# A change to a kernel

A Trainium2 kernel in raw Bass. Each change is traced through the code before it is run; then its result is given, and at the end why.

## The inputs

From the reference program:

~~~python
D_MODEL = 1024
BATCH = 1
SEQ = 256
DEPTH = 1
MEM_LEN = 256
MEM_HEADS = 4
MEM_HEAD_DIM = D_MODEL // MEM_HEADS
A_HEADS = 8
A_HEAD_DIM = 64
A_WIDTH = A_HEADS * A_HEAD_DIM
MOBA_BLOCK = 256
MOBA_TOPK = 3
B_HEADS = 4
B_QK_DIM = 64
B_V_DIM = 2 * B_QK_DIM
B_QK_WIDTH = B_HEADS * 2 * B_QK_DIM
B_WIDTH = B_HEADS * B_V_DIM
MIX_WIDTH = A_WIDTH + B_WIDTH
IN_WIDTH = 3 * A_WIDTH + 2 * B_QK_WIDTH + B_WIDTH
IN_SPLITS = [A_WIDTH, 2 * A_WIDTH, 3 * A_WIDTH, 3 * A_WIDTH + B_QK_WIDTH, 3 * A_WIDTH + 2 * B_QK_WIDTH]
N_ATT_HEADS = A_HEADS + B_HEADS
REL_BUCKETS = 32
REL_MAX_DIST = 128
D_FF = -(-8 * D_MODEL // (3 * 256)) * 256
Q_BLOCK = 128
EPS = 1e-6
NEG_INF = -1e30
DEPTH_2 = 2
HEAD_DIM = 64
ATTN_Q_HEADS = 8
ATTN_KV_HEADS = 2
ATTN_GROUP = ATTN_Q_HEADS // ATTN_KV_HEADS
WINDOW = 128
ATTN_BLOCK = 128
ROPE_THETA = 10000.0
ATTN_WIDTH = ATTN_Q_HEADS * HEAD_DIM
KV_WIDTH = ATTN_KV_HEADS * HEAD_DIM
CONV_WIDTH = D_MODEL // 2
SHORT_CONV_K = 3
GLA_HEADS = 4
def setup_inputs(seed=0):
    out = dict(first_inputs(seed))
    for name, value in second_inputs(seed + 1).items():
        if name != "x":
            out[name + "_2"] = value
    return out
def setup_inputs(seed=0):
    import zlib
    import numpy as np
    out = dict(_drawn_inputs(seed))
    spreads = {}
    factors = {'moba_out_g': 3.037,
     'diff_subln_g': 3.437,
     'cross_norm_g': 8.0,
     'mem_norm_g': 8.0,
     'ffn_norm_g': 3.022,
     'ffn_conv_b_2': 3.083,
     'ple_norm_2': 5.677,
     'hy_q_norm_2': 8.0,
     'hy_k_norm_2': 8.0,
     'gla_gate_bias_2': 2.961,
     'gla_o_norm_2': 3.019,
     'hy_sinks_2': 6.493}
    for name, (base, spread) in spreads.items():
        noise = np.random.default_rng([zlib.crc32(name.encode()), seed]).standard_normal(out[name].shape)
        drawn = base * np.exp(spread * noise) if base else spread * noise
        out[name] = __import__('jax').numpy.asarray(drawn.astype(out[name].dtype))
    for name, factor in factors.items():
        out[name] = (out[name] * factor).astype(out[name].dtype)
    return out
~~~

## The kernel

This version passes the check below. Parts that the changes do not touch are left out, as marked.

~~~python
from contextlib import ExitStack
import math
import numpy as np
import concourse.bass as bass
from concourse import mybir
F32 = mybir.dt.float32
F32R = mybir.dt.float32r
I32 = mybir.dt.int32
U8 = mybir.dt.uint8
ALU = mybir.AluOpType
ACT = mybir.ActivationFunctionType
AX_X = mybir.AxisListType.X
P = 128
T = 256
TT = T // P
DM = 1024
KT = DM // P
FF = 2816
FT = FF // P
U = 3
CHUNK = 16 * P
# ... lines 22 to 26 left out
N_DIST = 384
N_BUCKETS = 32
SKEW = 16
PIECES = (4, 2)
STILL_MATMULS = 6
ATT_HEADS = 12
# ... lines 33 to 38 stand in the diff
          ("ffn_norm_g", 8), ("final_norm_g", 8), ("mix_norm_2", 16), ("ffn_norm_2", 16), ("ple_norm_2", 16),
          ("gla_o_norm_2", 2), ("gla_gate_bias_2", 4), ("hy_conv_w_2", 12), ("hy_q_norm_2", 1), ("hy_k_norm_2", 1)]
PCOL = {}
_n = 0
for _name, _rows in PARAMS:
    PCOL[_name] = _n
    _n += _rows
N_PARAM = _n
CONV_COL = N_PARAM
N_CONV = 2 * 3 * 2 * FT
CONVB_COL = CONV_COL + N_CONV
# ... lines 50 to 55 left out
FIRST, COUNT, FIRST_OUT = {}, {}, {}
_c = _o = 0
for _name, _k, _outputs in PHASES:
    FIRST[_name], COUNT[_name], FIRST_OUT[_name] = _c, _k, _o
# ... lines 60 to 62 left out
DISTANCE = 112
FURTHER_COLS = DISTANCE // 4
W_SLOT = CHUNK + P
# ... lines 66 to 81 left out
class Counts:
    def __init__(self, engine):
        self.engine, self.taken, self.sent = engine, {}, {}
        self.per_turn = {}
    def next(self, sem, events=1):
        self.taken[sem] = self.taken.get(sem, 0) + events
        return self.taken[sem]
    def one(self, sem):
        self.sent[sem] = self.sent.get(sem, 0) + 1
        return 1
# ... lines 92 to 120 left out
def program(nc, io, out):
    with ExitStack() as stack:
        place = {"at": (nc.sbuf_base + 31) // 32 * 32}
        def at(name, offset, shape, dtype=F32):
            return nc.alloc_sbuf_tensor_at(name, [P] + shape, dtype, offset=offset)
# ... lines 126 to 132 left out
        w_hi = sb("w_hi", [U, W_SLOT], F32R)
        w_lo = sb("w_lo", [U, W_SLOT], F32R)
        x = sb("x", [KT, T])
        ROOM = 512
        A_AT = place["at"]
# ... lines 138 to 157 left out
        GLA = parts_at("gla_both", A_AT + DISTANCE)
# ... lines 159 to 166 left out
        rstd = sb("rstd", [T])
# ... lines 168 to 193 left out
        H = place["at"]
        H_SIZE = 52 * 1024 + 256
        TR = H + H_SIZE
        TR_SIZE = 17 * 1024 + 512
        assert TR + TR_SIZE <= nc.sbuf_usable_end, (TR + TR_SIZE, nc.sbuf_usable_end)
        KB = 1024
# ... lines 200 to 210 left out
        mem_k = tuple(tiles_at(name, TR + DISTANCE + offset * KB, KT) for name, offset in (("mem_k_hi", 8), ("mem_k_lo", 0)))
# ... lines 212 to 262 left out
        rope_n = at("rope_n", TR + 16 * KB, [T])
        rope_r = at("rope_r", TR + 12 * KB, [2, T])
# ... lines 265 to 267 left out
        gla_g = at("gla_g", H + 38 * KB, [4, T])
        level_mask_f = at("level_mask_f", H + 38 * KB, [(len(LEVELS) + 1) * P])
        gla_e = at("gla_e", H + 42 * KB, [4, T])
        gla_w = [at("gla_w0", H + 46 * KB, [4, T]), at("gla_w1", TR + 8 * KB, [4, T])]
        gla_lr = at("gla_lr", H + 50 * KB, [T])
        gla_o = at("gla_o", TR, [8, T])
# ... lines 274 to 281 stand in the diff
        D = [d_banks[:, i, :] for i in range(4)] + [g_banks[:, U, :]]
        UP = [[g_banks[:, 2 - 2 * u + other, :] for other in range(2)] for u in range(2)]
        STAT = 4
        bias_dram = nc.dram_tensor("bias_dram", (SKEW, ATT_HEADS * N_DIST), F32, kind="Internal").ap()
        def sem(name):
            return stack.enter_context(nc.semaphore(name))
        loaded = [sem(f"loaded{i}") for i in range(U)]
        hi_done, lo_done = sem("hi_done"), sem("lo_done")
        piece_loaded = [sem(f"piece_loaded{i}") for i in range(4)]
        piece_hi, piece_lo, got_table = sem("piece_hi"), sem("piece_lo"), sem("got_table")
        chunk_done, evicted = sem("chunk_done"), sem("evicted")
        full_dve, full_act = sem("full_dve"), sem("full_act")
        att_full, att_drained = sem("att_full"), sem("att_drained")
        drained_dve, drained_act = sem("drained_dve"), sem("drained_act")
        x_ready, x_gated = sem("x_ready"), sem("x_gated")
        x_hi_done, x_split = sem("x_hi_done"), sem("x_split")
        sq_done, sq_total, sq_for_pe, att_squared = sem("sq_done"), sem("sq_total"), sem("sq_for_pe"), sem("att_squared")
        mean_done, rough_done = sem("mean_done"), sem("rough_done")
        max_done, exp_done, probs_done = sem("max_done"), sem("exp_done"), sem("probs_done")
        mixed_ready = sem("mixed_ready")
        bank_hi = sem("bank_hi")
        lam_dots_done, lam_exp_done = sem("lam_dots_done"), sem("lam_exp_done")
        act_done, tap_done, conv_done = sem("act_done"), sem("tap_done"), sem("conv_done")
        hid_done, hid_hi_done, hid_split = sem("hid_done"), sem("hid_hi_done"), sem("hid_split")
# ... lines 306 to 311 stand in the diff
                             "gla_scores_done", "silu_done"))
        got_x = [sem(f"got_x{i}") for i in range(KT // 2)]
        got_const, got_par, got_conv, got_mem, got_bias, got_small, got_rope, got_p, got_gla, got_swap, got_kswap = (sem(s) for s in (
            "got_const", "got_par", "got_conv", "got_mem", "got_bias", "got_small", "got_rope", "got_p", "got_gla", "got_swap", "got_kswap"))
        still_ready = sem("still_ready")
        half_done, half_evicted = sem("half_done"), sem("half_evicted")
        hy_eps_done, conv_tapped, x_gained = sem("hy_eps_done"), sem("conv_tapped"), sem("x_gained")
        bias_stored, masked_row, out_stored = sem("bias_stored"), sem("masked_row"), sem("out_stored")
        cleared = sem("cleared")
        act_own, dve_own, pool_own = sem("act_own"), sem("dve_own"), sem("pool_own")
        def pcol(name, i=0):
            if not isinstance(name, str):
                return name[:, i:i + 1]
            c = PCOL[name] + i
            return par[:, c:c + 1]
        def weights_of(part, c, slot, cols=slice(0, CHUNK)):
            at_col = start_col(c)
            return part[:, slot, at_col + cols.start:at_col + cols.stop]
# ... lines 330 to 335 left out
        def flat(ap):
            return ap.rearrange("p a t -> p (a t)")
# ... lines 338 to 357 left out
        SQUARES = [sq_sum[:], sq[:, 0, :], sq[:, 1, :], newton[:]]
# ... lines 359 to 366 left out
        def _(sp):
            count = Counts(sp)
            def load(c, slot):
                if reused(c):
                    sp.wait_ge(lo_done, c - (U - 1))
                sp.dma_start(raw[:, slot, :], io["weights"][bass.ds(c, 1)].rearrange("o p c -> p (o c)")).then_inc(loaded[slot], 16)
            def swap_quarters(tiles):
                for i in range(4):
                    there, here = i * 32, (i ^ 1) * 32
                    sp.dma_start(hy_swap[there:there + 32, tiles, :], hy_qk[here:here + 32, tiles, :]).then_inc(got_swap, 16)
            def stream(first, last):
                count.each(last - first, lambda i, im: load(i + first, (im + first) % U))
            sp.dma_start(par[:, 0:N_PARAM], io["par"][:, 0:N_PARAM]).then_inc(got_par, 16)
            for i in range(PIECES[0]):
                landed = loaded[0] if i == PIECES[0] - 1 else piece_loaded[i]
                sp.dma_start(raw[:, 0, piece(0, i)], io["weights"][0][:, piece(0, i)]).then_inc(landed, 16)
            sp.dma_start(onehot[0:N_BUCKETS + 1, :], io["onehot"]).then_inc(got_table, 16)
            sp.dma_start(table[0:N_BUCKETS, :], io["rel_bias_table"]).then_inc(got_table, 16)
            for i in range(PIECES[1]):
                landed = loaded[1] if i == PIECES[1] - 1 else piece_loaded[PIECES[0] - 1 + i]
                sp.dma_start(raw[:, 1, piece(1, i)], io["weights"][1][:, piece(1, i)]).then_inc(landed, 16)
            load(2, 2)
            sp.dma_start(const[:], io["const"]).then_inc(got_const, 16)
            lambdas = io["diff_lambda"].rearrange("l a b -> (l a b)").partition_broadcast(P)
            sp.dma_start(lam_in[:].rearrange("p a b -> p (a b)"), lambdas).then_inc(got_small, 16)
            sp.dma_start(sinks[:], io["hy_sinks_2"].rearrange("l h -> (l h)").partition_broadcast(P)).then_inc(got_small, 16)
            for c in range(3, 5):
                load(c, c % U)
            sp.dma_start(mem_t[:], io["mem_t"]).then_inc(got_mem, 16)
            sp.wait_ge(drained_act, 1)
            copies = bias_rows[0:ATT_HEADS, :].unsqueeze(1).broadcast_to([ATT_HEADS, SKEW, N_DIST])
            sp.dma_start(bias_dram.rearrange("s (h c) -> h s c", h=ATT_HEADS), copies).then_inc(bias_stored, 16)
            load(5, 5 % U)
            load(6, 6 % U)
            sp.wait_ge(bias_stored, 16)
            width = ATT_HEADS * N_DIST
            step = P // SKEW
            for r in (0, 4, 1, 5, 2, 6, 3, 7):
                skewed = bass.AP(bias_dram.tensor, P - 1 - r, [[width - step, SKEW], [N_DIST, ATT_HEADS], [1, 2 * P]])
                sp.dma_start(bias_tab[r:P:step], skewed).then_inc(got_bias, 16)
            stream(7, FIRST["up0"] + U)
            sp.dma_start(par[:, CONV_COL:N_PCOLS], io["par"][:, CONV_COL:N_PCOLS]).then_inc(got_conv, 16)
            sp.dma_start(rope_i[:], io["positions_2"].rearrange("b s -> (b s)").partition_broadcast(P)).then_inc(got_rope, 16)
            stream(FIRST["up0"] + U, FIRST["hy_in"] + 7)
            sp.wait_ge(evicted, FIRST_OUT["hy_in"] + 2)
            swap_quarters(slice(0, 4))
            sp.wait_ge(qk_gained, 1)
            swap_quarters(slice(4, 5))
            for c in (7, 8):
                load(FIRST["hy_in"] + c, (FIRST["hy_in"] + c) % U)
            sp.wait_ge(qk_rotated, 1)
            for i in range(2):
                sp.dma_start(hy_kswap[(1 - i) * 64:(2 - i) * 64, :], hy_qk[i * 64:(i + 1) * 64, 4, :]).then_inc(got_kswap, 16)
            stream(FIRST["hy_in"] + 9, FIRST["ffn1"] + FT)
# ... lines 421 to 427 stand in the diff
            stream(FIRST["ffn2"] + FT, CHUNKS)
            parts = [slice(0, 2), slice(2, 4), slice(4, 6), slice(6, 7), slice(7, 8)]
            for i, part in enumerate(parts):
                sp.wait_ge(x_gated, len(parts) + i + 1)
                sp.dma_start(out[:, part, :], x[:, part, :]).then_inc(out_stored, 16)
            sp.wait_ge(out_stored, 16 * len(parts))
        @block.tensor
        def _(pe):
# ... lines 436 to 438 left out
            def acquire(b):
                if b in free_at:
                    pe.wait_ge(*free_at[b])
            def fill(b, last, full, drained):
                if last is not None:
                    last.then_inc(full, 1)
                due[drained] = due.get(drained, 0) + 1
                free_at[b] = (drained, due[drained])
                return free_at[b]
            def mm(out, lhsT, rhs, start=True, stop=True):
                return pe.matmul(out, lhsT, rhs, start=start, stop=stop, skip_group_check=True)
            def turn(out, src, n=P):
                return pe.transpose(out, src, ident[0:n, 0:n])
            def chunk(name, j, jm, moving, fresh=False, between=None, at_k=None, order=range(KT), in_d=None):
                c, n = j + FIRST[name], j + FIRST_OUT[name]
                slot, bank = (FIRST[name] + jm) % U, G[(FIRST_OUT[name] + jm) % U]
                pieces = PIECES[c] if isinstance(c, int) and c < len(PIECES) else 1
                if pieces == 1:
                    pe.wait_ge(lo_done, c + 1)
                if in_d is not None:
                    bank = D[in_d]
                    acquire(in_d)
                    free_at[in_d] = (evicted, n + 1)
                elif reused(n):
                    pe.wait_ge(evicted, n - (U - 1))
                for k in order:
                    if pieces > 1 and k == KT - KT // pieces:
                        pe.wait_ge(lo_done, c + 1)
                    elif pieces > 1 and k % (KT // pieces) == 0:
                        pe.wait_ge(piece_lo, piece_count(c, k // (KT // pieces)))
                    if k == at_k:
                        between()
                    if fresh:
                        pe.wait_ge(x_split, count.next(x_split))
                    for f in range(2):
                        cols = slice(k * 2 * P + f * P, k * 2 * P + (f + 1) * P)
                        to = bank[:, f * T:(f + 1) * T]
                        mm(to, weights_of(w_hi, c, slot, cols), moving[0][:, k, :], k == order[0] and f == 0, False)
                        mm(to, weights_of(w_hi, c, slot, cols), moving[1][:, k, :], False, False)
                        last = mm(to, weights_of(w_lo, c, slot, cols), moving[0][:, k, :], False, k == order[-1])
                last.then_inc(chunk_done, 1)
# ... lines 480 to 537 left out
            def norm_sum(squares=SQUARES, bank=STAT):
                pe.wait_ge(sq_total, count.next(sq_total))
                acquire(bank)
                fill(bank, mm(D[bank][:, 0:T], ones, squares[0][:, 0:T]), full_dve, mean_done)
            def gated_chunk(j, jm):
                fresh, second = (isinstance(j, int) and j == i for i in range(2))
                chunk("up0", j, jm, X0, fresh, between=norm_sum, at_k=KT // 2 if second else None)
            def outputs(name, moving):
                def body(j, jm):
                    early = isinstance(j, int)
# ... lines 548 to 581 left out
            def weigh_values(heads, values, place_of, per_bank, probs, probs_t, full=full_act, drained=drained_act):
                turned = {}
                for step in range(heads // 2 + 1):
# ... lines 585 to 591 left out
                    if step >= 1:
                        pair = (2 * step - 2, 2 * step - 1)
# ... lines 594 to 693 left out
            def conv_ffn(layer, moving):
                name = f"ffn{layer}"
                assert (FIRST_OUT[name] - 1) % U == 0
                def up(p, u):
                    place = up_place(p, u)
                    slot = (FIRST[name] + (place if isinstance(p, int) else u - LAG)) % U
                    early, c = isinstance(p, int) and p == 0, place + FIRST[name]
# ... lines 701 to 726 left out
                def body(p, _):
                    early = isinstance(p, int)
# ... lines 729 to 753 left out
            def sums_and_values():
                fill(3, query_sums(1), full_dve, mean_done)
                pe.wait_ge(evicted, FIRST_OUT["hy_in"] + 3)
# ... lines 757 to 759 left out
                hy_v_turned.extend(fill(1, last, full_act, drained_act))
# ... lines 761 to 773 left out
            for j in range(COUNT["hy_out"]):
                chunk("hy_out", j, j % U, HO, fresh=j == 0, order=(4, 5, 0, 1, 2, 3, 6, 7) if j == 0 else range(KT), in_d=j)
            def embedding(layer, moving):
                pe.wait_ge(p_split, count.next(p_split))
                c = FIRST[f"proj{layer}"]
                chunk_k(c, c % U, (p_hi, p_lo), 0, True, True, False)
                for b in range(4):
                    fill(b, None, None, drained_dve)
                for j in range(COUNT[f"gate{layer}"] - 1):
                    chunk(f"gate{layer}", j, j % U, moving, fresh=j == 0, between=norm_sum, at_k=6 if j == 0 else None)
# ... lines 784 to 820 stand in the diff
            def gla_level(i):
                if i == 0:
                    pe.wait_ge(evicted, FIRST_OUT["gla_in"] + 4)
                else:
                    pe.wait_ge(level_ready, count.next(level_ready))
                for t in range(TT):
                    b = (2 * i + t) % 4
                    cols = slice(t * P, (t + 1) * P)
                    acquire(b)
# ... lines 830 to 835 left out
                    fill(b, last, full_dve, drained_dve)
# ... lines 837 to 843 left out
            pe.wait_ge(evicted, FIRST_OUT["gla_in"] + 8)
            pe.wait_ge(gla_scores_done, count.next(gla_scores_done))
            for b in range(4):
# ... lines 847 to 853 left out
                fill(b, last, full_act, drained_act)
# ... lines 855 to 868 left out
        def _(act):
            count = Counts(act)
            count.per_turn = {s: 16 for s in loaded}
            def fn(out, in_, func=ACT.Copy, **kw):
                return act.activation(out, in_, func, **kw)
# ... lines 874 to 880 left out
            def ahead(name, j, jm):
                split_hi(j + (FIRST[name] + AHEAD), (FIRST[name] + jm + AHEAD) % U)
# ... lines 883 to 886 left out
            def hi_parts(moving, first, src, gains=None):
                for f in range(len(src)):
                    scale = {} if gains is None else {"scale": gains[f]}
# ... lines 890 to 951 left out
            def piece_to_hi(c, i):
# ... lines 953 to 957 left out
                fn(weights_of(w_hi, c, c, piece(c, i)), raw[:, c, piece(c, i)]).then_inc(hi_done if last else piece_hi, 1)
# ... lines 959 to 970 left out
            for j in range(1, W_IN_Q):
                if j > 1:
                    ahead("w_in", j, j % U)
                if j == 1:
                    act.wait_ge(lam_dots_done, count.next(lam_dots_done))
                    fn(lam_exp[:], lam_dot[:], ACT.Exp).then_inc(lam_exp_done, 1)
# ... lines 977 to 998 left out
            def pair_hi(name, j, to):
                act.wait_ge(chunk_done, FIRST[name] + j + 1)
                fn(flat(to[:, 2 * j:2 * j + 2, :]), G[(FIRST_OUT[name] + j) % U][:]).then_inc(bank_hi, 1)
            act.wait_ge(chunk_done, COUNT["w_in"])
            act.wait_ge(mixed_ready, count.next(mixed_ready))
            hi_parts(OUT, 0, [att_a[:, f, :] for f in range(4)], [pcol("moba_out_g", f) for f in range(4)])
            ahead("w_ck", 1, 1)
            pair_hi("w_ck", 0, mem_k[0])
            pair_hi("w_ck", 1, mem_k[0])
            ahead("w_ck", 2, 2)
            rough_rstd(2 * T)
            rough_rstd(2 * T, sq[:, 0, :], sq[:, 1, :], preload=False)
# ... lines 1011 to 1019 stand in the diff
            pair_hi("w_cq", 1, q_mem[0])
            for j in range(2, COUNT["w_cq"]):
                ahead("w_cq", j, j % U)
                pair_hi("w_cq", j, q_mem[0])
            ahead("w_cv", 0, 0)
            act.wait_ge(max_done, count.next(max_done))
            for m in range(8):
                last = fn(scores_mem[:, m, :], scores_mem[:, m, :], ACT.Exp, bias=neg_max[:, 0, m:m + 1],
                          scale=q_scale[:, m // 4:m // 4 + 1], accum_out=row_sum[:, 0, m:m + 1])
            last.then_inc(exp_done, 1)
            def value_hi(j):
                act.wait_ge(chunk_done, FIRST["w_cv"] + j + 1)
                for t in range(TT):
                    fn(mem_v[0][:, t, (j - 1) * 2 * P:(j + 1) * 2 * P], G[(j - 1 + t + FIRST_OUT["w_cv"]) % U][:],
                       scale=rstd_mem_tok[:, t:t + 1]).then_inc(bank_hi, 1)
# ... lines 1035 to 1038 left out
            for step in range(5):
                if step < 4:
                    act.wait_ge(full_act, count.next(full_act))
                    fn(probs_m[0][:, step, :], D[step % 2][:]).then_inc(bank_hi, 1)
                if step == 1:
                    value_hi(3)
                if step >= 1:
                    h = step - 1
                    act.wait_ge(full_act, count.next(full_act))
                    hi_parts(CO, 2 * h, [D[2 + h % 2][:, d * T:(d + 1) * T] for d in range(2)])
            residual("w_co", X0, "ffn_norm_g")
            def hidden_hi(j, jm, ring):
                act.wait_ge(hid_done, count.next(hid_done))
                fn(tile_at(hid_hi, j), ring[:, jm % U, :]).then_inc(hid_hi_done, 1)
# ... lines 1053 to 1058 left out
            def rope_tables():
                act.wait_ge(angles_done, 1)
                fn(sin_t[:], rope_r[:, 0, :], ACT.Sin)
                fn(cos_t[:], rope_r[:, 1, :], ACT.Sin).then_inc(rope_done, 1)
            def gated_body(j, jm):
                early = isinstance(j, int)
# ... lines 1065 to 1070 left out
                act.wait_ge(evicted, j + (FIRST_OUT["up0"] + 1))
# ... lines 1072 to 1082 left out
            def queries_and_keys(i):
                act.wait_ge(chunk_done, FIRST["hy_in"] + i + 1)
                bank = G[(FIRST_OUT["hy_in"] + i) % U]
                tiles = slice(2 * i, min(2 * i + 2, 5))
# ... lines 1087 to 1109 left out
            for t, cols in ((1, slice(P, 3 * P)), (0, slice(0, P))):
                act.wait_ge(max_done, count.next(max_done))
                fn(hy_sink[:, t, :], hy_sink[:, t, :], ACT.Exp).then_inc(sink_done, 1)
                for m in range(8):
                    last = fn(hy_scores[:, m, cols], hy_scores[:, m, cols], ACT.Exp, bias=neg_max[:, t, m:m + 1],
                              scale=hy_qscale[:, t, m:m + 1], accum_out=row_sum[:, t, m:m + 1])
# ... lines 1116 to 1143 left out
            def conv_ffn(layer, ple_moving):
# ... lines 1145 to 1150 left out
                def outer_taps(p, u):
                    act.wait_ge(evicted, p * 2 + (FIRST_OUT[name] + u + 1))
                    for f in range(2):
                        fn(conv_out[:, f, u, :], conv_in[:, u, f, 2:2 + T], ACT.Identity,
                           scale=column(CONV_COL, (2, 3), f, p * 2 + u), bias=column(CONVB_COL, (0, 1), f, p * 2 + u))
# ... lines 1156 to 1158 left out
                def gelu():
                    act.wait_ge(conv_done, count.next(conv_done))
                    fn(flat(conv_gelu), flat(conv_out[:, 0, :, :]), ACT.Gelu).then_inc(act_done, 1)
                def hidden_hi(p):
                    act.wait_ge(hid_done, count.next(hid_done))
                    fn(two_tiles_at(hid_hi, p), flat(conv_hid)).then_inc(hid_hi_done, 1)
# ... lines 1165 to 1195 left out
                fn(flat(p_hi), flat(p_in)).then_inc(p_hi_done, 1)
                for i in range(LAG):
                    c = FIRST[name] + COUNT[name] + i
                    split_hi(c, c % U)
                prep(x_ready, ple_moving, "ple_norm_2", (layer - 1) * KT)
                ahead(f"proj{layer}", 0, 0)
                gate = f"gate{layer}"
                ahead(gate, 0, 0)
                rough_rstd()
                act.preload_act_table(ACT.Sigmoid)
                for j in range(COUNT[gate] - 1):
                    act.wait_ge(evicted, out_count(gate, j))
                    fn(flat(ple_sig[:, j % 2, :, :]), flat(ple_z[:, j % 2, :, :]), ACT.Sigmoid).then_inc(act_done, 1)
# ... lines 1209 to 1215 stand in the diff
                for f in range(2):
                    if f == 0:
                        act.wait_ge(half_evicted, count.next(half_evicted))
                    else:
                        act.wait_ge(evicted, out_count(gate, 3))
                    fn(ple_sig[:, 1, f, :], ple_z[:, 1, f, :], ACT.Sigmoid).then_inc(act_done, 1)
                    if layer == 1:
                        act.wait_ge(x_gated, count.next(x_gated))
                        hi_parts(GLA, 6 + f, [x[:, 6 + f, :]], [pcol("mix_norm_2", KT + 6 + f)])
                if layer == 1:
                    squares(3, x)
            conv_ffn(1, P1)
            def gla_ahead(j):
                ahead("gla_in", j, j % U)
            def decays(i):
                act.wait_ge(decay_done, count.next(decay_done))
                e = flat((gla_e, gla_z)[i % 2])
                fn(e, e, ACT.Exp, scale=1.0 / 16.0).then_inc(expo_done, 1)
            gla_ahead(0)
# ... lines 1235 to 1242 stand in the diff
            gla_ahead(3)
            def open_gate(i):
                act.wait_ge(evicted, out_count("gla_in", i))
                og = flat(gla[:, 2 * i:2 * i + 2, :])
                return fn(og, og, ACT.Silu)
            for i in range(1, len(LEVELS) + 1):
                decays(i + 1)
                for j in {1: (4,), 2: (5, 6), 3: (7,), 5: (8,), 7: (9,)}.get(i, ()):
# ... lines 1251 to 1254 left out
            for b in range(4):
                from_bank(flat(gla_o[:, 2 * b:2 * b + 2, :]), D[b][:])
                act.wait_ge(drained_act, count.sent[drained_act])
                fn(head_squares(b), flat(gla_o[:, 2 * b:2 * b + 2, :]), ACT.Square).then_inc(o_squared, 1)
# ... lines 1259 to 1273 left out
        def _(dve):
            count = Counts(dve)
            def mul(out, a, b):
                return dve.tensor_tensor(out, a, b, ALU.mult)
            def add(out, a, b):
                return dve.tensor_tensor(out, a, b, ALU.add)
            def sub(out, a, b):
                return dve.tensor_tensor(out, a, b, ALU.subtract)
            def fused(out, a, scalar, b, op0, op1):
                return dve.scalar_tensor_tensor(out, a, scalar, b, op0, op1)
            def split_lo(c, slot):
# ... lines 1285 to 1287 left out
                sub(weights_of(w_lo, c, slot), raw[:, slot, :], weights_of(w_hi, c, slot).bitcast(F32)).then_inc(lo_done, 1)
            def ahead(name, j, jm):
                split_lo(j + (FIRST[name] + AHEAD), (FIRST[name] + jm + AHEAD) % U)
            def bank_of(name, j, jm):
                dve.wait_ge(chunk_done, j + (FIRST[name] + 1))
# ... lines 1293 to 1319 left out
            def token_norm(to=rstd, bank=STAT):
                mean(bank, DM)
                refine(to)
            def add_squares(first, last, squares=SQUARES):
                for i in range(first, last):
                    dve.wait_ge(sq_done, count.next(sq_done))
                    if i > 1:
                        dve.wait_ge(dve_own, count.sent[dve_own])
                    if i > 0:
                        add(squares[0], squares[0], squares[i]).then_inc(dve_own, count.one(dve_own))
# ... lines 1330 to 1346 left out
            def residual(name, moving, gain, g0=0, split_first=True):
                for j in range(COUNT[name]):
                    pair = x[:, 2 * j:2 * j + 2, :]
# ... lines 1350 to 1490 left out
            for b, (m, r) in enumerate(((mean_sq, rough), (sq[:, 0, :], sq[:, 1, :]))):
                refine(m, 2 * T, m, r)
                tiles = att_b[:, 2 * b:2 * b + 2, :]
# ... lines 1494 to 1543 left out
            def from_down(chunks, moving, gain, g0=0, split_first=False):
                for b in range(4):
# ... lines 1546 to 1549 left out
                    pair = x[:, 2 * b:2 * b + 2, :]
# ... lines 1551 to 1599 left out
            def gated_body(j, jm):
                early = isinstance(j, int)
# ... lines 1602 to 1694 left out
            for i in range(2):
# ... lines 1696 to 1711 left out
                tiles = hy_conv[:, 2 * i:2 * i + 2, :]
# ... lines 1713 to 1722 left out
            def conv_ffn(layer, ple_moving):
# ... lines 1724 to 1791 left out
                sub(flat(p_lo), flat(p_in), flat(p_hi).bitcast(F32)).then_inc(p_split, 1)
                from_down(c, ple_moving, "ple_norm_2", (layer - 1) * KT, split_first=True)
                gate = f"gate{layer}"
                ahead(f"proj{layer}", 0, 0)
                def finish(j):
                    dve.wait_ge(act_done, count.next(act_done))
                    m, pair = ple_mul[:, j % 2, :, :], x[:, 2 * j:2 * j + 2, :]
                    mul(m, ple_sig[:, j % 2, :, :], as_tiles(D[j][:])).then_inc(drained_dve, count.one(drained_dve))
                    dve.wait_ge(drained_dve, count.sent[drained_dve])
                    add(pair, pair, m).then_inc(x_gated, count.one(x_gated))
                token_norm()
                for j in range(COUNT[gate] - 1):
                    evict(gate, j, j % U, ple_z[:, j % 2, :, :])
                    finish(j)
# ... lines 1806 to 1815 stand in the diff
                    else:
                        dve.wait_ge(chunk_done, FIRST[gate] + COUNT[gate])
                    bank = (G[(FIRST_OUT[gate] + 3) % U], D[STAT])[f]
                    mul(ple_z[:, 1, f, :], bank[:, 0:T], rstd[:]).then_inc((half_evicted, evicted)[f], 1)
                def half_finish(f):
                    dve.wait_ge(act_done, count.next(act_done))
                    m, tile = ple_mul[:, 1, f, :], x[:, 6 + f, :]
                    mul(m, ple_sig[:, 1, f, :], D[3][:, f * T:(f + 1) * T]).then_inc(drained_dve, count.one(drained_dve))
                    dve.wait_ge(drained_dve, count.sent[drained_dve])
# ... lines 1825 to 1831 stand in the diff
                if layer == 1:
# ... lines 1833 to 1847 stand in the diff
                    if j == 1:
                        ahead("gla_in", j, j % U)
                elif 4 <= j < 8:
                    if j % 2 == 1:
                        evict_tokens("gla_in", j, gla_v[:, :, (j - 5) * 2 * P:(j - 3) * 2 * P], rstd_tok)
                    ahead("gla_in", j, j % U)
                else:
                    evict("gla_in", j, j % U, gla[:, 2 * j:2 * j + 2, :], split=split)
            sums = flat(gla_g)
            def blocks(ap, level):
                return flat(ap).rearrange("p (b h t) -> p b h t", h=2, t=level)
            def exponents(i):
                e = (gla_e, gla_z)[i % 2]
                if i <= len(LEVELS):
# ... lines 1862 to 1867 left out
                    else:
                        sub(to[:, :, 1, :], s[:, :, 1, :], middle).then_inc(dve_own, count.one(dve_own))
                    sub(to[:, :, 0, :], middle, s[:, :, 0, :]).then_inc(decay_done, 1)
# ... lines 1871 to 1873 left out
                for c in range(2):
                    sub(e4[:, :, c, :], s4[:, :, c, 63:64].broadcast_to([P, 4, 64]), s4[:, :, c, :]).then_inc(dve_own, count.one(dve_own))
                dve.wait_ge(dve_own, count.sent[dve_own])
                add(e4[:, :, 0, :], e4[:, :, 0, :], s4[:, :, 1, 63:64].broadcast_to([P, 4, 64])).then_inc(dve_own, count.one(dve_own))
                dve.tensor_copy(e4[:, :, 2, :], s4[:, :, 2, :]).then_inc(dve_own, count.one(dve_own))
                add(e4[:, :, 3, :], s4[:, :, 3, :], s4[:, :, 2, 63:64].broadcast_to([P, 4, 64])).then_inc(decay_done, 1)
            def decayed(i):
# ... lines 1881 to 1885 left out
                mul(to[:, :, 0, :], k[:, :, 0, :], ev[:, :, 0, :]).then_inc(dve_own, count.one(dve_own))
                mul(to[:, :, 1, :], q[:, :, 1, :], ev[:, :, 1, :]).then_inc(level_ready, count.one(level_ready))
            def keep_level(i):
                dve.wait_ge(drained_dve, count.sent[drained_dve])
                for t in range(TT):
                    dve.wait_ge(full_dve, count.next(full_dve))
                    to, keep, found = gla_s[:, t, :, :], over(level_mask[:, i, :], 4), as_tiles(D[(2 * i + t) % 4][:], P)
                    if i > 0:
                        n = LEVELS[i - 1]
                        to = to.rearrange("p h (b x t) -> p h b x t", x=2, t=n)[:, :, :, 1, :]
                        keep = right_halves(level_mask[:, i, :], n).unsqueeze(1).broadcast_to([P, 4, P // (2 * n), n])
# ... lines 1897 to 1922 stand in the diff
            exponents(1)
            turned_scale(rstd_tok)
            gla_evict(3, split=False)
            dve.wait_ge(evicted, count.sent[evicted])
            evictions = {1: 4, 2: 5, 3: 6, 5: 7, 7: 8}
            for i in range(1, len(LEVELS) + 1):
# ... lines 1929 to 1942 left out
            dve.wait_ge(full_dve, count.next(full_dve))
# ... lines 1944 to 1946 left out
            def gate_head(h):
# ... lines 1948 to 1950 left out
                gate = gla[:, 16 + 2 * h:18 + 2 * h, :]
                mul(gate, gate, gla_o[:, 2 * h:2 * h + 2, :]).then_inc(dve_own, count.one(dve_own))
                dve.wait_ge(dve_own, count.sent[dve_own])
            def gate_scaled(h):
# ... lines 1955 to 1957 left out
                mul(o, o, gla[:, 16 + 2 * h:18 + 2 * h, :]).then_inc(mixed_ready, count.one(mixed_ready))
            def scale_head(h):
                scale = mean_sq[:, h * T:(h + 1) * T]
                mul(gla_o[:, 2 * h:2 * h + 2, :], gla[:, 16 + 2 * h:18 + 2 * h, :], over(scale, 2)).then_inc(mixed_ready, count.one(mixed_ready))
# ... lines 1962 to 1976 left out
            for h in (2, 3):
                scale = sq[:, 0, (h % 2) * T:(h % 2 + 1) * T]
                mul(gla_o[:, 2 * h:2 * h + 2, :], gla_o[:, 2 * h:2 * h + 2, :], over(scale, 2)).then_inc(dve_own, count.one(dve_own))
# ... lines 1980 to 1983 left out
            sub(weights_of(w_lo, c, c % U, first_half), raw[:, c % U, first_half], weights_of(w_hi, c, c % U, first_half).bitcast(F32)).then_inc(dve_own, count.one(dve_own))
# ... lines 1985 to 1991 left out
            sub(weights_of(w_lo, c, c % U, second_half), raw[:, c % U, second_half], weights_of(w_hi, c, c % U, second_half).bitcast(F32)).then_inc(lo_done, 1)
            residual("gla_out", F2, "ffn_norm_2", KT)
            conv_ffn(2, P2)
        @block.gpsimd
        def _(pool):
            count = Counts(pool)
# ... lines 1998 to 2003 stand in the diff
            pool.memset(restart[:, 0::64], 0.0).then_inc(cleared, 1)
def constants():
    c = np.zeros((P, N_CONST), np.float32)
    i = np.arange(P)
    c[i, C_IDENT + i] = 1.0
    c[:, C_ONES:C_ONES + P] = 1.0
    c[:, C_HALF:C_HALF + P] = (i[:, None] // 64 == i[None, :] // 64)
    dist = P + i[:, None] - np.arange(2 * P)[None, :]
    c[:, C_WIN:C_WIN + 2 * P] = np.where((dist >= 0) & (dist < P), 0.0, MASKED)
    exponent = -np.arange(0, 64, 2, dtype=np.float32) / np.float32(64)
    c[:, C_FREQ] = np.power(np.float32(10000.0), exponent)[i % 32] * np.where(i % 64 < 32, -1.0, 1.0)
# ... lines 2015 to 2024 left out
def layout(inputs):
# ... lines 2026 to 2035 left out
        both = np.stack([gate.reshape(KT, P, FT, P), up.reshape(KT, P, FT, P)], axis=3)
# ... lines 2037 to 2045 left out
    low_rank = 2 * DM
    weights = {
# ... lines 2048 to 2053 left out
        "gla_in": with_values(np.concatenate([gla_w[:, :low_rank], gla_w[:, low_rank + 16:]], axis=1), DM, 2 * DM),
        "gla_out": over_outputs(a["gla_w_out_2"][0])}
    for i in range(2):
        weights[f"ffn{i + 1}"] = interleaved(gate_and_up(up2[i][:, :FF], up2[i][:, FF:]), over_k(a["ffn_w_down_2"][i]))
        weights[f"proj{i + 1}"] = over_k(a["ple_w_proj_2"][i])
        weights[f"gate{i + 1}"] = over_outputs(a["ple_w_gate_2"][i])
    twice = ("hy_q_norm_2", "hy_k_norm_2")
    vectors = [np.concatenate([a[name].reshape(-1)] * (2 if name in twice else 1)).reshape(-1, P) for name, _ in PARAMS]
    vectors += [a["ffn_conv_w_2"].reshape(-1, P), a["ffn_conv_b_2"].reshape(-1, P)]
    moved = {
# ... lines 2064 to 2071 stand in the diff
    import concourse.bacc as bacc
    from concourse.bass_utils import run_bass_kernel_spmd
    arrays = layout(inputs)
    arrays.update(constants())
    nc = bacc.Bacc("TRN2", target_bir_lowering=False, num_devices=1)
    io = {name: nc.dram_tensor(name, a.shape, mybir.dt.from_np(a.dtype), kind="ExternalInput").ap() for name, a in arrays.items()}
    out = nc.dram_tensor("out", (P, KT, T), F32, kind="ExternalOutput").ap()
    program(nc, io, out)
    r = run_bass_kernel_spmd(nc, [arrays], core_ids=[0])
    return r.results[0]["out"].transpose(2, 1, 0).reshape(1, T, DM)
~~~

## The check

Each version is built for the chip and then run in the instruction-level simulator with its race detector on. The run must end, and the outputs must be finite and agree with the reference within bounds. A version can fail by a data race, a semaphore race, a deadlock, NaN or inf, wrong values, a read of memory that it has not written, or a refusal by the build. The simulator fills memory that was never written with NaN and refuses most reads of bytes that still belong to an earlier tile.

## Change 1, to the kernel above

~~~diff
--- before.py
+++ after.py
@@ -33,6 +33,8 @@
 LEVELS = (64, 32, 16, 8, 4, 2, 1)
 PAIRS = FT // 2
 LAG = 2
+LR_ROWS = 32
+UP_ROWS = LR_ROWS + 1
 C_IDENT, C_ONES, C_HALF, C_WIN, C_FREQ = 0, 128, 256, 384, 640
 N_CONST = 641
 PARAMS = [("mix_norm_g", 8), ("moba_out_g", 4), ("diff_subln_g", 1), ("cross_norm_g", 8), ("mem_norm_g", 8),
@@ -274,8 +276,8 @@
         gla_z = at("gla_z", TR + 12 * KB, [4, T])
         gla_wlr = at("gla_wlr", TR + 16 * KB, [KT, 16])
         gla_up = at("gla_up", COS_AT, [512])
-        gla_wlr_hi = at("gla_wlr_hi", TR + 16 * KB + 512, [KT, 16], F32R)
-        gla_wlr_lo = at("gla_wlr_lo", TR + 17 * KB, [KT, 16], F32R)
+        gla_wlr_both = at("gla_wlr_both", TR + 16 * KB + 512, [KT, LR_ROWS], F32R)
+        gla_wlr_hi, gla_wlr_lo = gla_wlr_both[:, :, 0:16], gla_wlr_both[:, :, 16:32]
         g_banks = stack.enter_context(nc.psum_tensor("g", [P, 4, 512], F32))
         d_banks = stack.enter_context(nc.psum_tensor("d", [P, 4, 512], F32))
         G = [g_banks[:, i, :] for i in range(U)]
@@ -306,6 +308,7 @@
         p_hi_done, p_split = sem("p_hi_done"), sem("p_split")
         angles_done, rope_done, qk_gained, qk_rotated, sink_done = (
             sem(s) for s in ("angles_done", "rope_done", "qk_gained", "qk_rotated", "sink_done"))
+        bias_row = sem("bias_row")
         lr_full, lr_hi_done, lr_split, o_squared = sem("lr_full"), sem("lr_hi_done"), sem("lr_split"), sem("o_squared")
         lr_ready, logit_done, soft_done, decay_done, expo_done, level_ready, gla_scores_done, silu_done = (
             sem(s) for s in ("lr_ready", "logit_done", "soft_done", "decay_done", "expo_done", "level_ready",
@@ -421,7 +424,7 @@
             sp.dma_start(p_in[:], io["p_t"][0]).then_inc(got_p, 16)
             stream(FIRST["ffn1"] + FT, FIRST["gla_in"])
             sp.dma_start(gla_wlr[:], io["gla_w_lr"]).then_inc(got_gla, 16)
-            sp.dma_start(gla_up[0:16, :], io["gla_w_gate_up_2"][0]).then_inc(got_gla, 16)
+            sp.dma_start(gla_up[0:UP_ROWS, :], io["gla_up"]).then_inc(got_gla, 16)
             sp.dma_start(level_mask_f[:], io["level_mask"]).then_inc(got_gla, 16)
             stream(FIRST["gla_in"], FIRST["ffn2"] + FT)
             sp.dma_start(p_in[:], io["p_t"][1]).then_inc(got_p, 16)
@@ -784,37 +787,58 @@
                 chunk_halves(f"gate{layer}", COUNT[f"gate{layer}"] - 1, moving)
             conv_ffn(1, F1)
             embedding(1, P1)
+            def part_chunk(name, j, moving, tiles):
+                c, n = j + FIRST[name], j + FIRST_OUT[name]
+                if 0 in tiles:
+                    pe.wait_ge(lo_done, c + 1)
+                    pe.wait_ge(evicted, n - (U - 1))
+                for k in tiles:
+                    if j == 0:
+                        pe.wait_ge(x_split, count.next(x_split))
+                    for f in range(2):
+                        cols, to = slice(k * 2 * P + f * P, k * 2 * P + (f + 1) * P), G[n % U][:, f * T:(f + 1) * T]
+                        mm(to, weights_of(w_hi, c, c % U, cols), moving[0][:, k, :], k == 0 and f == 0, False)
+                        mm(to, weights_of(w_hi, c, c % U, cols), moving[1][:, k, :], False, False)
+                        last = mm(to, weights_of(w_lo, c, c % U, cols), moving[0][:, k, :], False, k == KT - 1)
+                if KT - 1 in tiles:
+                    last.then_inc(chunk_done, 1)
             def gla_chunk(j):
                 if 4 <= j < 8:
                     chunk_tokens("gla_in", j, GLA, j % 2)
                 else:
-                    chunk("gla_in", j, j % U, GLA, fresh=j == 0, between={0: low_rank_ahead, 1: norm_sum, 9: scores_across}.get(j),
-                          at_k={0: KT - 1, 1: 3, 9: 6}.get(j))
+                    chunk("gla_in", j, j % U, GLA, between={2: gates_up, 9: scores_across}.get(j), at_k={2: 6, 9: 6}.get(j))
             def scores_across():
                 pe.wait_ge(level_ready, count.next(level_ready))
                 acquire(0)
                 for h in range(4):
                     last = mm(D[0][:, h * P:(h + 1) * P], gla_w[0][:, h, 0:P], gla_w[0][:, h, P:2 * P])
                 fill(0, last, full_dve, gla_scores_done)
-            def low_rank_tile(k):
-                mm(D[0][0:16, 0:T], gla_wlr_hi[:, k, :], GLA[0][:, k, :], k == 0, False)
-                mm(D[0][0:16, 0:T], gla_wlr_hi[:, k, :], GLA[1][:, k, :], False, False)
-                return mm(D[0][0:16, 0:T], gla_wlr_lo[:, k, :], GLA[0][:, k, :], False, k == KT - 1)
+            def low_rank(tiles):
+                for k in tiles:
+                    for part in range(2):
+                        last = mm(D[0][0:LR_ROWS, 0:T], gla_wlr_both[:, k, :], GLA[part][:, k, :], k == 0 and part == 0, k == KT - 1 and part == 1)
+                return last
             def low_rank_ahead():
                 pe.wait_ge(lr_split, count.next(lr_split))
                 acquire(0)
-                for k in range(KT - 1):
-                    low_rank_tile(k)
-            gla_chunk(0)
-            fill(0, low_rank_tile(KT - 1), lr_full, lr_ready)
-            gla_chunk(1)
-            pe.wait_ge(lr_ready, count.next(lr_ready))
-            for b in (1, 2):
-                acquire(b)
-                for f in range(2):
-                    h = 2 * (b - 1) + f
-                    last = mm(D[b][:, f * T:(f + 1) * T], gla_up[0:16, h * P:(h + 1) * P], gla_lr[0:16, :])
-                fill(b, last, full_dve, drained_dve)
+                low_rank(range(6))
+            early, late = range(6), range(6, KT)
+            for j in range(2):
+                part_chunk("gla_in", j, GLA, early)
+            low_rank_ahead()
+            part_chunk("gla_in", 0, GLA, late)
+            fill(0, low_rank(late), lr_full, lr_ready)
+            part_chunk("gla_in", 1, GLA, late)
+            norm_sum()
+            def gates_up():
+                pe.wait_ge(lr_ready, count.next(lr_ready))
+                pe.wait_ge(bias_row, 1)
+                for b in (1, 2):
+                    acquire(b)
+                    for f in range(2):
+                        h = 2 * (b - 1) + f
+                        last = mm(D[b][:, f * T:(f + 1) * T], gla_up[0:UP_ROWS, h * P:(h + 1) * P], gla_lr[0:UP_ROWS, :])
+                    fill(b, last, full_act, drained_dve)
             gla_chunk(2)
             turn_scale(rstd, FIRST_OUT["gla_in"] + 1)
             gla_chunk(3)
@@ -1011,9 +1035,10 @@
             for b in range(2):
                 act.wait_ge(mixed_ready, count.next(mixed_ready))
                 hi_parts(OUT, 4 + 2 * b, [att_b[:, 2 * b + f, :] for f in range(2)], [subln_g[:, 0:1]] * 2)
-            ahead("w_ck", 3, 0)
-            pair_hi("w_ck", 2, mem_k[0])
-            pair_hi("w_ck", 3, mem_k[0])
+                if b == 0:
+                    ahead("w_ck", 3, 0)
+                    pair_hi("w_ck", 2, mem_k[0])
+                    pair_hi("w_ck", 3, mem_k[0])
             residual("w_out", C, "cross_norm_g")
             opening("w_cq")
             pair_hi("w_cq", 0, q_mem[0])
@@ -1209,7 +1234,7 @@
                     ahead(gate, j + 1, (j + 1) % U)
                     if layer == 1 and j == 1:
                         act.wait_ge(got_gla, count.next(got_gla, 16 * 3))
-                        fn(flat(gla_wlr_hi), flat(gla_wlr)).then_inc(lr_hi_done, 1)
+                        fn(gla_wlr_hi, gla_wlr[:]).then_inc(lr_hi_done, 1)
                     if layer == 1:
                         act.wait_ge(x_gated, count.next(x_gated))
                         prep_pair(GLA, "mix_norm_2", KT, x, j)
@@ -1235,8 +1260,13 @@
             rough_rstd()
             gla_ahead(1)
             gla_ahead(2)
-            act.wait_ge(logit_done, count.next(logit_done))
-            fn(flat(gla_e), flat(gla_e), ACT.Exp).then_inc(act_own, count.one(act_own))
+            act.preload_act_table(ACT.Exp)
+            for b in range(2):
+                act.wait_ge(full_act, count.next(full_act))
+                last = fn(flat(gla_e[:, 2 * b:2 * b + 2, :]), D[1 + b][:], ACT.Abs)
+            last.then_inc(act_own, count.one(act_own))
+            act.wait_ge(act_own, count.sent[act_own])
+            fn(flat(gla_e), flat(gla_e), ACT.Exp, scale=-1.0).then_inc(act_own, count.one(act_own))
             act.wait_ge(act_own, count.sent[act_own])
             fn(flat(gla_e), flat(gla_e), ACT.Ln, bias=ones[:, 0:1]).then_inc(soft_done, 1)
             decays(1)
@@ -1806,10 +1836,10 @@
                     if layer == 1:
                         dve.wait_ge(x_gated, count.sent[x_gated])
                         prep_pair(GLA, "mix_norm_2", KT, x, j)
+                ahead(gate, 3, 0)
                 if layer == 1:
-                    add_squares(0, 2)
                     dve.wait_ge(lr_hi_done, count.next(lr_hi_done))
-                    sub(flat(gla_wlr_lo), flat(gla_wlr), flat(gla_wlr_hi).bitcast(F32)).then_inc(lr_split, 1)
+                    sub(gla_wlr_lo, gla_wlr[:], gla_wlr_hi.bitcast(F32)).then_inc(lr_split, 1)
                 def half_evict(f):
                     if f == 0:
                         dve.wait_ge(half_done, count.next(half_done))
@@ -1825,7 +1855,7 @@
                     add(tile, tile, m).then_inc(x_gated, count.one(x_gated))
                 half_evict(0)
                 if layer == 1:
-                    add_squares(2, 3)
+                    add_squares(0, 2)
                 half_finish(0)
                 half_evict(1)
                 count.one(evicted)
@@ -1833,15 +1863,12 @@
                     lo_parts(GLA, 6, [x[:, 6, :]], [pcol("mix_norm_2", KT + 6)])
                 half_finish(1)
                 if layer == 1:
+                    add_squares(2, 3)
                     lo_parts(GLA, 7, [x[:, 7, :]], [pcol("mix_norm_2", KT + 7)])
-                ahead(gate, 3, 0)
-                if layer == 1:
                     add_squares(3, 4)
                     halve_squares()
             conv_ffn(1, P1)
             def gla_evict(j, split=True):
-                if j == 0:
-                    token_norm()
                 if j < 2:
                     fused(gla[:, 2 * j:2 * j + 2, :], bank_of("gla_in", j, j % U), float(P) ** -0.5, over(rstd[:], 2),
                                     ALU.mult, ALU.mult).then_inc(evicted, count.one(evicted))
@@ -1897,26 +1924,18 @@
                         found = D[(2 * i + t) % 4][:, 0:2 * P].rearrange("p (h b t) -> p h b t", h=4, t=n)
                     dve.copy_predicated(to, keep, found).then_inc(drained_dve, count.one(drained_dve))
             ahead("gla_in", 0, 0)
+            token_norm()
+            dve.wait_ge(lr_full, count.next(lr_full))
+            mul(gla_lr[0:LR_ROWS, :], D[0][0:LR_ROWS, 0:T], rstd[0:LR_ROWS, :]).then_inc(lr_ready, 1)
             gla_evict(0)
-            dve.wait_ge(lr_full, count.next(lr_full))
-            mul(gla_lr[0:16, :], D[0][0:16, 0:T], rstd[0:16, :]).then_inc(lr_ready, 1)
             gla_evict(1)
             dve.tensor_copy(flat(level_mask), level_mask_f[:]).then_inc(dve_own, count.one(dve_own))
-            for b in range(2):
-                dve.wait_ge(full_dve, count.next(full_dve))
-                for f in range(2):
-                    h = 2 * b + f
-                    last = dve.tensor_scalar(gla_z[:, h, :], D[1 + b][:, f * T:(f + 1) * T], pcol("gla_gate_bias_2", h), None, ALU.add)
-                    if f == 0:
-                        last.then_inc(dve_own, count.one(dve_own))
-                last.then_inc(drained_dve, count.one(drained_dve))
-            dve.wait_ge(dve_own, count.sent[dve_own])
-            dve.wait_ge(drained_dve, count.sent[drained_dve])
-            fused(flat(gla_e), flat(gla_z), -1.0, flat(gla_z), ALU.mult, ALU.min).then_inc(logit_done, 1)
             gla_evict(2)
             dve.wait_ge(soft_done, count.next(soft_done))
-            fused(flat(gla_z), flat(gla_z), 0.0, flat(gla_e), ALU.min, ALU.subtract).then_inc(dve_own, count.one(dve_own))
-            dve.wait_ge(dve_own, count.sent[dve_own])
+            for b in range(2):
+                pair = slice(2 * b, 2 * b + 2)
+                fused(flat(gla_z[:, pair, :]), D[1 + b][:], 0.0, flat(gla_e[:, pair, :]), ALU.min, ALU.subtract).then_inc(drained_dve, count.one(drained_dve))
+            dve.wait_ge(drained_dve, count.sent[drained_dve])
             dve.wait_ge(cleared, 1)
             dve.tensor_tensor_scan(sums, restart, flat(gla_z), 0.0, ALU.mult, ALU.add).then_inc(dve_own, count.one(dve_own))
             dve.wait_ge(dve_own, count.sent[dve_own])
@@ -1998,6 +2017,8 @@
             pool.memset(table[N_BUCKETS:N_BUCKETS + 1, :], MASKED).then_inc(masked_row, count.one(masked_row))
             pool.wait_ge(masked_row, count.sent[masked_row])
             pool.wait_ge(x_gated, 1)
+            pool.memset(gla_lr[LR_ROWS:UP_ROWS, :], 1.0).then_inc(bias_row, 1)
+            pool.wait_ge(bias_row, 1)
             pool.memset(gla_s[:], 0.0)
             pool.memset(restart, 1.0).then_inc(pool_own, 1)
             pool.wait_ge(pool_own, 1)
@@ -2064,8 +2085,9 @@
         "weights": np.concatenate([weights[name] for name, _, _ in PHASES]),
         "par": np.concatenate(vectors).T, "x_t": features_first(a["x"][0]), "mem_t": features_first(a["mem"][0]),
         "p_t": np.stack([features_first(v[0]) for v in a["p_2"]]),
+        "gla_up": np.concatenate([a["gla_w_gate_up_2"][0]] * (LR_ROWS // 16) + [a["gla_gate_bias_2"].reshape(1, -1)]),
         "gla_w_lr": gla_w[:, low_rank:low_rank + 16].reshape(KT, P, 16).transpose(1, 0, 2)}
-    for name in ("rel_bias_table", "diff_lambda", "hy_sinks_2", "positions_2", "gla_w_gate_up_2"):
+    for name in ("rel_bias_table", "diff_lambda", "hy_sinks_2", "positions_2"):
         moved[name] = a[name]
     return {name: np.ascontiguousarray(v) for name, v in moved.items()}
 def kernel(**inputs):
~~~

### Trace

1. The diff, in order.
   - Constants `LR_ROWS = 32` and `UP_ROWS = 33`.
   - `gla_wlr_both` replaces the hi and lo tiles.
   - New semaphore `bias_row`.
   - The `gla_up` DMA grows to 33 rows.
   - PE: `part_chunk` for gla_in 0 and 1, `low_rank` into D[0] rows 0:32, and `gates_up` inside chunk 2, filling D[1] and D[2] with `full_act`.
   - ACT: w_ck work moves into the `b == 0` trip, the `gla_wlr_hi` write changes shape, and an Abs/Exp/Ln chain reads D[1] and D[2].
   - DVE: `ahead(gate, 3, 0)` moves earlier, `add_squares` calls move later, `token_norm` is hoisted, the logit block goes, and the fused min reads PSUM.
   - Pool: memset of `gla_lr` row 32.
   - Host: the `gla_up` array.

2. Space of `gla_wlr_both`. It starts at TR+16896 and takes 8·32·4 = 1024 bytes, so it ends at TR+17920. `TR_SIZE` is 17·1024+512 = 17920. The old lo tile ended on the same byte, and `gla_wlr` ends at TR+16896. The fit is exact.

3. Are the slices written and read consistently? hi is `[:, :, 0:16]` and lo is `[:, :, 16:32]`, each [P,8,16], and `gla_wlr[:]` has the same shape. ACT writes hi, then `lr_hi_done`. DVE writes lo, then `lr_split`. PE waits `lr_split` in `low_rank_ahead` before reading all 32 columns. Every byte read has a writer.

4. Arithmetic of the low rank. Rows 0-15 get W_hi·(X_hi+X_lo) and rows 16-31 get W_lo·(X_hi+X_lo). `gla_up` repeats the up matrix twice, so K sums both halves. Row 32 of `gla_lr` is 1.0 and row 32 of `gla_up` is the bias, 4·128 = 512 wide. Scaling by `rstd` covers rows 0:32 only, so the bias is unscaled, as before. K=33 from partition 0 is the row count that `onehot[0:N_BUCKETS + 1]` also has. DMA source and destination are both [33,512].

5. Who makes `gla_up` visible to PE? ACT waits 48 on `got_gla` before `lr_hi_done`. That passes through DVE's `lr_split` to PE. All three DMAs have landed by then, the widened rows included.

6. `part_chunk`, with n0 = FIRST_OUT["gla_in"]. j=0 waits `evicted` n0-2; its bank last held out n0-3. j=1 waits n0-1; its bank last held n0-2. Both values arrive once gate outputs 1 and 2 are evicted, before the halves finish. Slots are `c % U`. Start is set only at k=0, f=0; the f=1 half finds cleared bits and overwrites, as the Trainium skill's PSUM page describes. The two open groups and D[0]'s group lie in separate banks, so no `first_mm` clears another group's bits.

7. Can j=1 early use a tile before it is split? j=0 has consumed `x_split` for k=0..5 first, and for 6 and 7 before `low_rank(late)` and j=1 late. That makes eight waits in total, the number the old `fresh` chunk took. `chunk_done` rises for 0 and then 1, in order.

8. Does PE hang on `lo_done` for gla_in 1? ACT's calls (two splits of proj and gate0, then `ahead` twice) are consistent with AHEAD = 2. Then `ahead(gate, 3, 0)` splits gla_in 1, whose slot held gate chunk 2. DVE has already evicted gate 2, so its matmuls are over. ACT's hi half is issued in its j=2 trip, which needs gate eviction 2. The moved call closes without a cycle, and it precedes PE's early j=1.

9. The squares. `add_squares(0, 2)` now follows `half_evict(0)`, `(2, 3)` follows `half_finish(1)`, then `(3, 4)`. Four `sq_done` waits remain, in index order, and the `i > 1` wait on `dve_own` remains. ACT's square 3 needs `x_gated`, which DVE sends before its last add. ACT's printed trips wait for no add.

10. `token_norm` hoisted. PE runs `norm_sum` after part 1 late, needing `sq_total` and STAT free, both produced earlier. DVE then refines `rstd`. Formerly the consumer `fused(... over(rstd[:], 2))` followed directly with only a `chunk_done` wait between, so the norm's own ending must cover its reader. The new reader is the `mul` into `gla_lr`, behind `lr_full`. PE's `lr_full` fill precedes `norm_sum`, so no cycle arises. `turn_scale(rstd, ...)` still waits for the first gla eviction, which follows the norm.

11. `gates_up` at k=6 of chunk 2. It needs `lr_ready` 1 (the DVE mul before evict 0), `bias_row` 1 and D[1], D[2] drained by gate finishes 1 and 2. Chunk 2 needs `lo_done` from `ahead("gla_in", 0, 0)`, issued before `token_norm`. DVE reaches `gla_evict(2)` and then `soft_done`. ACT's chain waits only on `full_act` after two aheads, which need chunks 0 and 1. No loop closes.

12. Semaphore pairing. PE fills D[1], D[2] with two `full_act` and ACT takes two. The two `full_dve` waits left DVE together with the two fills. `drained_dve` still gets two increments, in bank order, now from the fused reads. ACT's Abs reads precede `soft_done`, so DVE and ACT never read one bank unordered.

13. Values: `gla_e` = |z|, then exp(-|z|), then ln(1+·). DVE computes min(z,0) minus that: log-sigmoid as before. `act_own` separates the stages. Abs exists as a ScalarE function. DVE has one PSUM tensor input, which is legal. The scan waits `drained_dve`, so `gla_z` is complete. `level_mask_f` ends at H+42 KB, where `gla_e` begins.

14. Pool memset of row 32. Start partition 32, bytes H+50 KB to +51 KB. DVE writes rows 0:32 only, hence disjoint. It runs after `x_gated` 1, when the first gate pair of layer 1 is done (layer 1 sends five, matching SP's later `len(parts) + i + 1`). The tenants of that kilobyte during the gate phase are in lines left out; the printed lines show no conflict.

15. ACT's w_ck move. ACT now waits `chunk_done` for w_ck 2 and 3 before splitting OUT tiles 6 and 7. Could DVE need those tiles' hi part before evicting w_ck 0 and 1? DVE's lines there are left out. `bank_hi` for w_ck 0 and 1 is sent earlier, and the relative order of `mixed_ready` is unchanged. No printed line closes a cycle.

16. The riskiest places are the early row-32 memset, gated by `pool.wait_ge(x_gated, 1)`, and the ACT reorder of step 15. What the change adds pairs up in counts, banks and bytes. The forecast is a pass, with the remaining doubt on a hang or overlap in the omitted lines.

Verdict before the run: it passes the check (chance of passing: 77 in 100).

### Result

The version passed the check. It also gave the right result on a Trainium2 chip.

## Why change 1 passed

A near version failed with a data race:

~~~text
RaceCondition: Serialization hazard (Pool instruction with Q7 core 0 writing SBUF partitions 32-47 then Pool instruction with Q7 core 2 writing SBUF partitions 32-47): the earlier instruction is Pool instruction #6 and engine Pool is only synchronized with Pool instructions through #5 when the current instruction issues; two Q7 cores both reading, or both writing, the same 16 SBUF partitions at the same time can corrupt data and hang the Pool engine (seen on trn2 hardware). Make the Pool engine wait for the earlier instruction's completion before it issues the current one.
Earlier instruction:
[cut]
~~~

From that version to this one:

~~~diff
--- before.py
+++ after.py
@@ -2019,4 +2019,5 @@
             pool.wait_ge(x_gated, 1)
             pool.memset(gla_lr[LR_ROWS:UP_ROWS, :], 1.0).then_inc(bias_row, 1)
+            pool.wait_ge(bias_row, 1)
             pool.memset(gla_s[:], 0.0)
             pool.memset(restart, 1.0).then_inc(pool_own, 1)
~~~

The place most easily broken is the new Pool memset, `pool.memset(gla_lr[LR_ROWS:UP_ROWS, :], 1.0)`. It starts at partition 32, and in a Pool compute instruction the Q7 cores are counted from the operand's start partition, so core 0 writes there. The next instruction, `pool.memset(gla_s[:], 0.0)`, covers all partitions from 0, so core 2 writes partitions 32-47.

The two memsets write different tiles, yet two different Q7 cores can be writing the same 16 partitions at once. The Trainium skill's GPSIMD page says consecutive Pool instructions are not a barrier between cores. Its warning covers a read of what another core wrote. The rule that two writers of the same partitions also collide comes from the message, which reports it as seen on trn2 hardware.

The line that keeps it right is `pool.wait_ge(bias_row, 1)` after the memset, which holds Pool until the row has completed. The near version differs only by that line. Its message names core 0 and then core 2, both writing partitions 32-47, with Pool instruction #6 as the earlier one. The later instruction is cut from the message, but the `gla_s` memset is the first one that the missing wait separates from the row; the `restart` memset after it also stands behind that wait.

The same semaphore also orders the row before PE's read in `gates_up`, through `pe.wait_ge(bias_row, 1)`.

The trace in hindsight. The forecast was right. Steps 5, 11 and 12 decided it by pairing the new semaphores and waits, but the real risk was missed. Step 14 considered only the bytes and tenants of the Pool memset, never its neighbour `gla_s` or the wait between them, and step 16 named `pool.wait_ge(x_gated, 1)` as the gate, which does not separate the two memsets. The rstd ending (step 10), the earlier tenants of the row (step 14) and the w_ck order (step 15) rested on left-out lines; the passing run found no race or deadlock there, and the chip run gave the right result.

To carry over. When a Pool compute instruction starting at a nonzero partition is added beside one starting at 0, map both to Q7 cores from their own start partitions, and look for a completion wait between them even if their tiles are disjoint.
